# A change to a kernel

A Trainium2 kernel in raw Bass. Each change is traced through the code before it is run; then its result is given, and at the end why.

## The inputs

From the reference program:

~~~python
D_MODEL = 1024
BATCH = 1
SEQ = 1024
DEPTH = 2
N_META = 16
BLOCK_Q = 128
PAD = BLOCK_Q - N_META
HG_WIDTH = D_MODEL // 2
HG_HEADS = 4
HG_DK = HG_WIDTH // HG_HEADS
HG_DV = HG_WIDTH // HG_HEADS
HG_CHUNK = 64
DA_WIDTH = D_MODEL // 4
DA_HEADS = 4
DA_DV = DA_WIDTH // DA_HEADS
DA_DQK = DA_DV // 2
FX_WIDTH = D_MODEL // 4
FX_HEADS = 4
FX_DH = FX_WIDTH // FX_HEADS
MIX_WIDTH = HG_WIDTH + DA_WIDTH + FX_WIDTH
IN_SIZES = (HG_WIDTH, HG_WIDTH, HG_WIDTH, HG_WIDTH,
            DA_WIDTH, DA_WIDTH, DA_WIDTH,
            FX_WIDTH, FX_WIDTH, FX_WIDTH, FX_HEADS)
IN_WIDTH = sum(IN_SIZES)
N_GROUPS = 4
EXPERTS_PER_GROUP = 8
N_EXPERTS = N_GROUPS * EXPERTS_PER_GROUP
TOP_K = 2
D_EXPERT = D_MODEL // 2
MOE_BLOCK = 128
ROPE_THETA = 10000.0
EPS = 1e-6
NEG = -1e30
TINY = 1e-30
kernel_name = "hymba_hgrn2_diff_fox_hmoe"
_drawn_inputs = setup_inputs
def setup_inputs(seed: int = 0) -> dict:
    key = jax.random.key(seed)
    ks = jax.random.split(key, 20)
    nrm = jax.random.normal
    f32 = jnp.float32
    return {
        "x": nrm(ks[0], (BATCH, SEQ, D_MODEL), f32),
        "meta_tokens": nrm(ks[1], (N_META, D_MODEL), f32),
        "norm_mix": 1.0 + 0.02 * nrm(ks[2], (DEPTH, D_MODEL), f32),
        "w_in": nrm(ks[3], (DEPTH, D_MODEL, IN_WIDTH), f32) * D_MODEL ** -0.5,
        "hgrn_lb": 0.5 * nrm(ks[4], (DEPTH, HG_WIDTH), f32),
        "hgrn_norm": 1.0 + 0.02 * nrm(ks[5], (DEPTH, HG_DV), f32),
        "diff_lambda": 0.1 * nrm(ks[6], (DEPTH, 4, DA_DQK), f32),
        "diff_norm": 1.0 + 0.02 * nrm(ks[7], (DEPTH, DA_DV), f32),
        "fox_bias": 3.0 + 0.1 * nrm(ks[8], (DEPTH, FX_HEADS), f32),
        "fox_norm": 1.0 + 0.02 * nrm(ks[9], (DEPTH, FX_DH), f32),
        "w_out": nrm(ks[10], (DEPTH, MIX_WIDTH, D_MODEL), f32) * MIX_WIDTH ** -0.5,
        "norm_ffn": 1.0 + 0.02 * nrm(ks[11], (DEPTH, D_MODEL), f32),
        "w_group": nrm(ks[12], (DEPTH, D_MODEL, N_GROUPS), f32) * D_MODEL ** -0.5,
        "b_group": 0.01 * nrm(ks[13], (DEPTH, N_GROUPS), f32),
        "w_router": nrm(ks[14], (DEPTH, D_MODEL, N_EXPERTS), f32) * D_MODEL ** -0.5,
        "b_router": 0.01 * nrm(ks[15], (DEPTH, N_EXPERTS), f32),
        "w1": nrm(ks[16], (DEPTH, N_EXPERTS, D_MODEL, D_EXPERT), f32) * D_MODEL ** -0.5,
        "w3": nrm(ks[17], (DEPTH, N_EXPERTS, D_MODEL, D_EXPERT), f32) * D_MODEL ** -0.5,
        "w2": nrm(ks[18], (DEPTH, N_EXPERTS, D_EXPERT, D_MODEL), f32) * D_EXPERT ** -0.5,
        "norm_final": 1.0 + 0.02 * nrm(ks[19], (D_MODEL,), f32),
    }
def setup_inputs(seed=0):
    import zlib
    import numpy as np
    out = dict(_drawn_inputs(seed))
    spreads = {}
    factors = {'b_group': 3.755, 'b_router': 3.046, 'norm_final': 2.835}
    for name, (base, spread) in spreads.items():
        noise = np.random.default_rng([zlib.crc32(name.encode()), seed]).standard_normal(out[name].shape)
        drawn = base * np.exp(spread * noise) if base else spread * noise
        out[name] = __import__('jax').numpy.asarray(drawn.astype(out[name].dtype))
    for name, factor in factors.items():
        out[name] = (out[name] * factor).astype(out[name].dtype)
    return out
~~~

## The kernel

This version passes the check below. Parts that the changes do not touch are left out, as marked.

~~~python
import math
from contextlib import ExitStack
import numpy as np
import concourse.bass as bass
from concourse import mybir
F32 = mybir.dt.float32
I32 = mybir.dt.int32
F32R = mybir.dt.float32r
ALU = mybir.AluOpType
ACT = mybir.ActivationFunctionType
AX = mybir.AxisListType
D = 1024
SEQ = 1024
DEPTH = 2
META = 16
L = META + SEQ
P = 128
T = 1 + SEQ // P
KD = D // P
HEADS = 4
HW = 128
AW = 64
# ... lines 23 to 48 left out
ONE = 1
# ... lines 50 to 66 left out
def bundles(j):
    return [list(range(i, min(i + 4, j + 1))) for i in range(0, j + 1, 4)]
FIRST = [sum(len(bundles(i)) for i in range(j)) for j in range(T + 1)]
BUNDLES = FIRST[T]
ALL = 2 * HEADS
TILES = ALL * T
TURNS = ALL * BUNDLES
def maps_of(n):
    return 2 if n < HEADS else 1
UNITS = [(n, j, c) for n in range(ALL) for j in range(T) for c in range(maps_of(n))]
# ... lines 77 to 82 left out
CUTS = [(0, 260), (260, 520), (520, 780), (780, L)]
PARTS = len(CUTS)
QA = [0]
QD = [0]
for n_ in range(ALL):
# ... lines 88 to 102 left out
    1: [[], [], [], ["a2.2@6"], [], []],
    2: [["g@2"], [], [], [], ["a2.3@6"], []],
    3: [[], [], [], [], ["a3.0@2"], []],
    4: [["a3.1@2"], [], ["a3.2@2"], [], [], []],
    5: [[], [], ["a3.3@2"], [], [], []],
    6: [[], [], ["o@6"], [], ["h@6"], []],
    7: [[], [], ["a0.0@6+", "a0.1@6+"], [], [], []],
    8: [[], [], ["a0.2@6+", "a0.3@6+", "a1.0@2+"], ["a1.1@2+"], ["a1.2@2+"], []]}
DURING_V = [[(0, p) for p in now] for now in (
    ["a0@2"], ["b0@7"], ["a1@2"], ["c0@7"], ["d0@2", "b1@7"], ["e0@2"], ["f0@7", "a2@2"], ["c1@7"], ["d1@2", "b2@7"],
    ["e1@2"], ["f1@7", "a3@2"], ["c2@7"], ["d2@2", "b3@7"], ["e2@2"], ["f2@7", "c3@2"], ["d3@7"], ["e3@2"], ["f3@7"])]
DURING_V[15].append((1, "a0@6"))
DURING_V[17].append((1, "b0@5"))
DURING_V += [[(1, "a1@6")]]
def pieces_at(slot):
    n, at = divmod(slot, T * SLOTS_OF)
    j, s = divmod(at, SLOTS_OF)
    out = [(1, "c0@2"), (1, "d0@6")] if slot == 0 else []
    if not 0 <= n < ALL:
        return out
    for plan in (PLAN_DA, PLAN_FX):
        for piece in plan.get(j, [[]] * SLOTS_OF)[s]:
            target = n + 2 if piece[-1] == "+" else n + 1
            piece = piece.rstrip("+")
            if piece[0] in "ohg":
                mine = (n >= 1 or piece[0] != "g") and (plan is PLAN_DA) == (n + 1 < HEADS)
# ... lines 129 to 134 stand in the diff
    def __init__(self, engine, semaphore, every, base=0):
        self.engine, self.semaphore, self.every, self.base = engine, semaphore, every, ONE + base
    def begin(self, turn):
        self.turn, self.n = turn, 0
        self.last = (self.semaphore, self.base + turn * self.every)
    def made(self, instruction):
        self.n += 1
        instruction.then_inc(self.semaphore, 1)
        self.last = (self.semaphore, self.base + self.turn * self.every + self.n)
    def after(self, semaphore, value):
        self.last = (semaphore, ONE + value)
    def settle(self):
        self.engine.wait_ge(*self.last)
    def end(self):
        assert self.n == self.every, (self.semaphore, self.n, self.every)
def build(nc, A, out, stop=PHASES, depth=DEPTH):
    nc.disable_value_cache = True
    with ExitStack() as ctx:
        def sb(name, shape, dt=F32):
            return ctx.enter_context(nc.sbuf_tensor(name, shape, dt))
        from_one = []
        def signal(name):
            return ctx.enter_context(nc.semaphore(name))
        def sem(name):
            from_one.append(signal(name))
            return from_one[-1]
# ... lines 161 to 195 left out
        with nc.sbuf_tensor("arena", [P, ARENA], F32) as arena:
# ... lines 197 to 225 left out
        QK = s.take(len(LEVELS), L)
# ... lines 227 to 237 left out
        oh = arena[:, x_at:x_at + T * HW].rearrange("p (j v) -> p j v", j=T)
# ... lines 239 to 251 left out
        DK = rounded[:, at:at + L]
        sel = gamma_r[:, :].rearrange("p (a n) -> p a n", a=8)
        at += L
        causal_r, ident_r = (rounded[:, at + i * P:at + (i + 1) * P] for i in range(2))
        at += 2 * P
        dh, dl = (rounded[0:HEADS, at + i * L:at + (i + 1) * L] for i in (1, 2))
        assert at + 3 * L == ROUNDED
        s = Place(SCRATCH + at)
        powers = [s.take(L) for _ in range(4)]
        ffx = powers[0][0:HEADS]
        raw = s.take(wide)
        V = s.take(T, 2 * HEADS * AW)
        WT = s.take(3, 512)
        fl = WT.rearrange("p a b -> p (a b)")[0:HEADS, 0:L]
        cos = s.take(L)
        sin = s.take(L)
        SK, SQ = cos, sin
        swap = s.take(P)
        fx_c = s.take(1 + 1 + HEADS)
        OT = s.take(4 * P + META)
        twice = s.take(AW)
        ah = s.take(T, AW)
        rinv_a = s.take(2, 2 * T)
        w_qk = [mix[:, 0:KD, D - 2 * P + b * P:D - P + b * P] for b in range(2)]
        def weights_in(n, j, c):
            t = n * T + j
# ... lines 278 to 283 stand in the diff
            return OT[:, (j - 1) % 4 * P:(j - 1) % 4 * P + P]
        def fold_of(kind):
            return {"o": range(0, 1), "h": range(1, 5), "g": range(5, T)}[kind]
        s = Place(0)
        w_o = s.take(KD, D)
        s = Place(SCRATCH + 8 * D)
        uT2 = s.take(KD, L)
        mT = s.take(2, KD, P)
        s = Place(SCRATCH + 8 * D + KD * L)
        lgT = s.take(L)
        E = [s.take(T, EXPERTS), s.take(T, EXPERTS)]
        both = s.take(T, EXPERTS)
        assert s.at <= SCRATCH + 8 * D + KD * L + 2 * KD * P
        s = Place(SCRATCH + 8 * D + KD * L + 2 * KD * P)
        w_r = s.take(KD, ROUTES)
        ones = s.take(P)
        earlier = s.take(P)
        b_r = s.take(ROUTES)
        valid = s.take(T)
        first4 = s.take(GROUPS)
        first8 = s.take(PER_GROUP)
        route_c = s.take(SPAN + 4 * T + 2)
        in_span, slot_no = route_c[:, 0:SPAN], route_c[:, SPAN + 4 * T:SPAN + 4 * T + 1]
        half_no = route_c[:, SPAN + 4 * T + 1:SPAN + 4 * T + 2]
        token_no = route_c[:, SPAN:SPAN + 4 * T].rearrange("p (j k a) -> p j k a", k=2, a=2)
        lg = s.take(T, ROUTES)
# ... lines 310 to 341 left out
        after = s.take(1)
# ... lines 343 to 383 left out
        ps = ctx.enter_context(nc.psum_tensor("ps", [P, 8, 512], F32))
# ... lines 385 to 390 left out
        met, passed = signal("met"), signal("passed")
# ... lines 392 to 398 left out
        for which in ("mixn", "ffnn"):
# ... lines 400 to 418 left out
        t_T, t_WT, t_pv, t_oc = sem("t_T"), sem("t_WT"), sem("t_pv"), sem("t_oc")
# ... lines 420 to 445 left out
        def wait_alone(engine, semaphore, value):
            engine.wait_ge(semaphore, value)
            if not isinstance(value, int):
                engine.sem_inc(passed, 1)
# ... lines 450 to 459 left out
        def _(sp):
# ... lines 461 to 492 left out
            for layer in range(depth):
# ... lines 494 to 515 left out
                if stop > 2:
                    for dst, src in ((sel_read, "c_sel"), (swap, "c_swap"), (cos, "c_cos"), (sin, "c_sin"), (fx_c, "c_fx")):
                        sp.dma_start(dst, A[src]).then_inc(v_t, 16)
                    for n in (2, 3, 4, 5):
                        wait_alone(sp, t_proj, ONE + layer * ALL * PARTS + (n - 1) * PARTS)
# ... lines 521 to 528 left out
                    for n in (6, 7):
                        wait_alone(sp, t_proj, ONE + layer * ALL * PARTS + n * PARTS)
                        load_qk(n)
                    load_gamma(A["norm_ffn"][layer])
                    wait_alone(sp, t_proj, ONE + layer * ALL * PARTS + ALL * PARTS)
# ... lines 534 to 591 left out
        def _(act):
# ... lines 593 to 603 left out
            def norm_copy(which, turn, j):
                r = rows(j)
                act.wait_ge(n_tp[which], ONE + turn * 2 * T + 2 * j + 1)
                act.activation((uT, uT2)[which][:, 0:4, cols(j)], ps[:, 2, :].rearrange("p (k n) -> p k n", k=4)[:, :, 0:r],
                               ACT.Copy).then_inc(n_ua[which], 1)
# ... lines 609 to 623 left out
            def piece_act(layer, n, piece):
                kind, bank = piece[0], int(piece[-1])
                if kind in "ohgbf" or piece[2:4] in (".0", ".1", ".2"):
                    return
                x = int(piece[1])
                (lo, hi), H0 = CUTS[x], layer * ALL * PARTS
                ops, done = operands_of(n), layer * QA[ALL] + QA[n]
                if kind == "a" and n < HEADS:
                    act.wait_ge(t_proj, ONE + H0 + n * PARTS + x + 1)
                    act.wait_ge(t_parts, ONE + layer * HEADS * PARTS + n * PARTS + x)
                    act.activation(raw[:, 0:hi - lo], ps[:, bank, 0:hi - lo], ACT.Copy).then_inc(t_raw, 1)
                elif kind == "a":
                    act.wait_ge(t_proj, ONE + H0 + n * PARTS + x + 1)
                    act.activation(ops[1][AW:2 * AW, lo:hi], ps[AW:2 * AW, bank, 0:hi - lo], ACT.Copy).then_inc(t_qa, 1)
                    act.wait_ge(t_qa, ONE + done + 2 * x + 1)
                    act.activation(ops[1][0:AW, lo:hi], ops[1].bitcast(F32)[AW:2 * AW, lo:hi], ACT.Copy)\
                       .then_inc(t_qa, 1)
                else:
                    g = "cde".index(kind)
                    act.wait_ge(t_rep, ONE + layer * HEADS * 4 * PARTS + n * 4 * PARTS + 4 * x + g + 1)
                    act.activation(ops[g][:, lo:hi], ps[:, bank, 0:hi - lo], ACT.Copy).then_inc(t_qa, 1)
            def during_act(layer, at):
                for n, piece in DURING_V[at - 1] if at else []:
                    piece_act(layer, n, piece)
            def pieces_act(layer, slot):
                for n, piece in pieces_at(slot - 1):
                    piece_act(layer, n, piece)
            def decay_act(layer, n):
                act.wait_ge(t_dec, layer * 2 * HEADS * 16 + 2 * HEADS * 16)
                act.activation(operands_of(n)[3], SQ, ACT.Copy, scale=fx_c[:, 2 + n - HEADS:3 + n - HEADS])\
                   .then_inc(t_qa, 1)
            def attend_act(layer):
                U0, G0, J0 = layer * len(UNITS), layer * TURNS, layer * TILES
                def exps(u):
                    n, j, c = UNITS[u]
                    t, r, wide_, side, at = n * T + j, rows(j), META + P * j, side_of(u, j), 2 * j + c
                    act.wait_ge(t_max, ONE + U0 + u + 1)
                    if c == 0 and t >= 3:
                        act.wait_ge(t_T, ONE + G0 + first_turn(t - 2 if t <= HEADS * T else t - 3))
                    act.activation(weights_in(n, j, c)[0:r, 0:wide_], flat[0:r, side:side + wide_], ACT.Exp,
                                   bias=negmax[0:r, at:at + 1], accum_out=rowsum[0:r, at:at + 1]).then_inc(t_P, 1)
                def turned(t, b):
                    n, j = divmod(t, T)
                    g, tiles, r = first_turn(t) + b, bundles(j)[b], rows(j)
                    act.wait_ge(t_T, ONE + G0 + g + 1)
# ... lines 669 to 675 stand in the diff
                    act.wait_ge(t_pv, ONE + G0 + first_turn(t + 1))
                    done = (layer * ALL + n) * 3
                    if j == 0 and n:
                        act.wait_ge(t_row, ONE + done - 2)
                    if j == 1:
                        act.wait_ge(t_row, ONE + done)
                    if j == 5:
                        act.wait_ge(t_row, ONE + done + 2)
                    act.activation(turned_out(j), ps[0:P if j else AW, 7, at:at + rows(j)], ACT.Copy).then_inc(t_oc, 1)
                exps(0)
                exps(1)
                for t in range(TILES + 2):
                    n, j = divmod(t, T)
                    slot = t * SLOTS_OF
                    if j == 4 and 1 <= n < ALL:
                        head_rstd(t_ss, t_a, t_rstd, layer * ALL + n - 1, AW)
                    new = ahead(t) if t < TILES else []
                    late = new[1:] if n < HEADS and j == T - 2 else []
                    mine = 1 <= t <= TILES and (t - 1) // T < HEADS
                    parts_ = len(bundles((t - 1) % T)) if mine else 0
                    middle = HEADS <= (t - 1) // T < ALL and len(bundles((t - 1) % T)) > 1
                    if new:
                        exps(new[0])
                    pieces_act(layer, slot)
                    if t >= 2:
                        copy_out(t - 2)
                    pieces_act(layer, slot + 1)
                    if mine:
                        turned(t - 1, 0)
                    pieces_act(layer, slot + 2)
                    if not late:
                        for u in new[1:]:
                            exps(u)
                    pieces_act(layer, slot + 3)
                    if parts_ > 1 or middle:
                        turned(t - 1, 1)
                    pieces_act(layer, slot + 4)
                    if parts_ > 2:
                        turned(t - 1, 2)
                    for u in late:
                        exps(u)
                    pieces_act(layer, slot + 5)
                    if HEADS - 1 <= n < ALL - 1 and j == (6 if n < HEADS else 5):
                        decay_act(layer, n + 1)
                head_rstd(t_ss, t_a, t_rstd, layer * ALL + ALL - 1, AW)
            def head_rstd(ready, own, done, turn, width):
                act.wait_ge(ready, ONE + turn + 1)
                act.activation(lnss[:, :], ss[:, :], ACT.Ln, bias=eps[:, :], scale=1.0 / width).then_inc(own, 1)
                act.wait_ge(own, ONE + turn + 1)
                act.activation(rstd[:, :], lnss[:, :], ACT.Exp, scale=-0.5).then_inc(done, 1)
            for layer in range(depth):
                meet(act, layer, 0)
                if stop > 1:
                    wait_alone(act, s_clean, layer * CLEANS + 2)
                    for head in range(HEADS):
                        t = layer * HEADS + head
                        def copy_ig(j):
                            r = rows(j)
                            act.wait_ge(h_ig, ONE + t * T + j + 1)
                            if j == 0:
# ... lines 736 to 739 left out
                                for q in range(QUARTERS):
                                    done = act.activation(ig[0:META, 0, q * n:(q + 1) * n], ps[quarter(q), 6, 0:n],
                                                          ACT.Copy)
                                done.then_inc(h_igc, 1)
                            else:
                                act.activation(ig[0:r, j, :], ps[0:r, 6 + j % 2, 0:2 * HW], ACT.Copy).then_inc(h_igc, 1)
# ... lines 746 to 774 left out
                        for j in range(T):
                            r = rows(j)
                            if j < T - 1:
                                act.wait_ge(h_ktT, ONE + t * (T - 1) + j + 1)
                                act.wait_ge(h_ds, ONE + t * (T - 1) + max(j - 1, 0))
                                act.activation(KtT[0:r, j % 2, :], ps[0:r, 2, 0:P], ACT.Copy).then_inc(h_ktTc, 1)
# ... lines 781 to 783 left out
                            act.activation(oh[0:r, j, :], ps[0:r, 5, 0:HW], ACT.Copy).then_inc(h_oc, 1)
# ... lines 785 to 791 left out
                if stop > 2:
                    def copy_v(j):
                        act.wait_ge(v_p, ONE + layer * T + j + 1)
                        if j == 0:
                            n = 2 * HEADS * AW // QUARTERS
                            for q in range(QUARTERS):
                                done = act.activation(V[0:META, 0, q * n:(q + 1) * n], ps[quarter(q), 3, 0:n], ACT.Copy)
                            done.then_inc(v_c, 1)
                        else:
                            act.activation(V[:, j, :], ps[:, 3 + j % 2, :], ACT.Copy).then_inc(v_c, 1)
# ... lines 802 to 820 left out
                if stop > 4:
                    steps[1].begin(layer)
                    def copy_mT(j):
                        act.wait_ge(p_tp, ONE + layer * 2 * T + 2 * j + 1)
                        act.wait_ge(p_mm, ONE + layer * T + max(j - 1, 0))
                        act.activation(mT[:, j % 2, 0:4, 0:rows(j)],
                                       ps[:, 6, :].rearrange("p (k n) -> p k n", k=4)[:, :, 0:rows(j)],
                                       ACT.Copy).then_inc(p_ta, 1)
# ... lines 829 to 839 left out
                    for c in range(2):
                        act.activation(lgT[0:ROUTES, c * EARLY:(c + 1) * EARLY], ps[64 * c:64 * c + ROUTES, 3, 0:EARLY],
                                       ACT.Copy).then_inc(r_turn, 1)
                    meet(act, layer, 4)
                if stop > 5:
                    act.wait_ge(r_lg, ONE + layer * 3 + 2)
                    for c in range(2):
                        act.activation(lgT[0:ROUTES, 2 * EARLY + c * P:2 * EARLY + (c + 1) * P],
                                       ps[64 * c:64 * c + ROUTES, 4, 0:P], ACT.Copy).then_inc(r_turn, 1)
# ... lines 849 to 853 left out
                if stop > 6:
# ... lines 855 to 858 left out
                    act.activation(XT[:, 0:4, :].rearrange("p k n -> p (k n)"), ps[:, 5, :], ACT.Copy)\
                       .then_inc(m_xtc, 1)
                    with act.Fori(0, count) as i:
# ... lines 862 to 868 left out
                        act.activation(GT[:, 0:2, :].rearrange("p k n -> p (k n)"), ps[:, 7, 0:2 * P],
                                       ACT.Copy).then_inc(m_gtc, 1)
                        act.wait_ge(m_gt, ONE + t * 3 + 2)
                        act.activation(GT[:, 2:4, :].rearrange("p k n -> p (k n)"), ps[:, 1, 0:2 * P],
                                       ACT.Copy).then_inc(m_gtc, 1)
                        act.wait_ge(m_y[0], ONE + t + 1)
                        act.wait_ge(m_free, ONE + t)
                        act.activation(yb[:, 0, 0:512], ps[:, 3, :], ACT.Copy).then_inc(m_ya, 1)
# ... lines 877 to 880 left out
                        act.activation(XT[:, 0:4, :].rearrange("p k n -> p (k n)"), ps[:, 5, :], ACT.Copy)\
# ... lines 882 to 884 left out
                        act.activation(GT[:, 0:2, :].rearrange("p k n -> p (k n)"), ps[:, 7, 0:2 * P],
                                       ACT.Copy).then_inc(m_gtc, 1)
                        act.wait_ge(m_y[1], ONE + t + 1)
                        act.wait_ge(m_free, ONE + t)
                        act.activation(yb[:, 1, 0:512], ps[:, 3, :], ACT.Copy).then_inc(m_ya, 1)
                    meet(act, layer, 6)
                if stop > 7:
                    steps[0].begin(layer + 1)
                    for j in range(T + 1):
# ... lines 894 to 896 left out
                        if j >= 1:
# ... lines 898 to 900 left out
                            act.activation(uT[:, 4:8, cols(j - 1)],
                                           ps[:, 5, :].rearrange("p (k n) -> p k n", k=4)[:, :, 0:r], ACT.Copy)\
# ... lines 903 to 905 left out
        def _(pe):
# ... lines 907 to 947 left out
            def piece_pe(layer, n, piece):
                kind, bank = piece[0], int(piece[-1])
                opens = piece[2:4] in ("@%d" % bank, ".0") or kind in "ohg"
# ... lines 951 to 954 left out
                if kind in "ohg":
# ... lines 956 to 962 left out
                    pending[bank] = [(t_ah, ONE + (layer * ALL + n) * 3 + "ohg".index(kind) + 1)]
                    return
                x = int(piece[1])
# ... lines 966 to 968 left out
                if kind == "a":
                    part = [2 * int(piece[3]), 2 * int(piece[3]) + 1] if piece[2] == "." else range(KD)
# ... lines 971 to 982 left out
                    else:
                        pending[bank] = [(t_qa, ONE + layer * QA[ALL] + QA[n] + 2 * x + 1),
                                         (t_qd, ONE + layer * QD[ALL] + QD[n] + x + 1)]
# ... lines 986 to 989 left out
                else:
# ... lines 991 to 996 left out
                    if kind == "f":
                        pending[bank] = [(t_qd, ONE + layer * QD[ALL] + QD[n] + x + 1)]
                    else:
                        pending[bank] = [(t_qa, ONE + layer * QA[ALL] + QA[n] + 3 * x + g + 1)]
            def during_pe(layer, at):
                for n, piece in DURING_V[at]:
                    piece_pe(layer, n, piece)
            def pieces_pe(layer, slot):
                for n, piece in pieces_at(slot):
                    piece_pe(layer, n, piece)
            def attend_pe(layer):
                U0, G0, J0 = layer * len(UNITS), layer * TURNS, layer * TILES
                def scores(u):
                    n, j, c = UNITS[u]
                    r, wide_, side, ops = rows(j), META + P * j, side_of(u, j), operands_of(n)
                    if j == 0 and c == 0:
                        pe.wait_ge(t_qa, ONE + layer * QA[ALL] + QA[n + 1])
                        pe.wait_ge(t_qd, ONE + layer * QD[ALL] + QD[n + 1])
                    if n == HEADS and j == 0:
                        pe.wait_ge(t_dk, ONE + layer * 3 + 3)
                    for bank in range(side // BANK, (side + wide_ - 1) // BANK + 1):
                        take_bank(bank)
                        scored[bank] = u
                    if u >= 2:
                        pe.wait_ge(t_P, ONE + U0 + u - (0 if j == T - 1 and c == 1 else 1))
                    pairs_ = [(ops[2 * c], ops[2 * c + 1])] if n < HEADS else \
                        [(ops[0], ops[1]), (ops[0], ops[2]), (ops[3], DK)]
                    for x, y in pieces(side, wide_):
                        for i, (q, k) in enumerate(pairs_):
                            mm = pe.matmul(flat[0:r, side + x:side + y], q[:, cols(j)], k[:, x:y],
                                           start=(i == 0), stop=False, skip_group_check=True)
                        lo = max(x, cols(j).start)
                        if lo < y:
                            at = lo - cols(j).start
                            mm = pe.matmul(flat[0:r, side + lo:side + y], ident_r[:, 0:r], causal_r[:, at:at + y - lo],
                                           start=False, stop=True, skip_group_check=True)
                    mm.then_inc(t_S, 1)
                def turn_weights(t, b):
                    n, j = divmod(t, T)
                    g, r, c0 = first_turn(t) + b, rows(j), LAST[t] - maps_of(n) + 1
                    if b == 0:
                        semaphore, value = (t_W, layer * HEADS * T + t + 1) if n < HEADS else (t_P, U0 + c0 + 1)
                        if j == 0:
# ... lines 1040 to 1053 stand in the diff
                    n, j = divmod(t, T)
                    g, r, at = first_turn(t) + b, rows(j), t % 2 * P
                    wait_alone(pe, t_WT, ONE + G0 + g + 1)
                    if b == 0 and t:
                        wait_alone(pe, t_oc, ONE + J0 + t)
                    for m, i in enumerate(bundles(j)[b]):
                        half, keys = i % 2 * AW, block_of(i, j)[0]
                        mm = pe.matmul(ps[half:half + AW, 7, at:at + r], V[0:keys, i, n * AW:(n + 1) * AW],
                                       WT[0:keys, g % 3, m * P:m * P + r], start=(i < 2), stop=(i >= j - 1),
                                       skip_group_check=True)
                    mm.then_inc(t_pv, 1)
                scored.clear()
                scores(0)
                scores(1)
                for t in range(TILES + 2):
                    n, j = divmod(t, T)
                    slot = t * SLOTS_OF
                    new = ahead(t) if t < TILES else []
                    late = new[1:] if n < HEADS and j == T - 2 else []
                    parts_ = len(bundles((t - 1) % T)) if 1 <= t <= TILES else 0
                    if new:
                        scores(new[0])
                    pieces_pe(layer, slot)
                    if t >= 2:
                        outputs(t - 2, len(bundles((t - 2) % T)) - 1)
                    pieces_pe(layer, slot + 1)
                    if parts_:
                        turn_weights(t - 1, 0)
                    pieces_pe(layer, slot + 2)
                    if not late:
                        for u in new[1:]:
                            scores(u)
                    pieces_pe(layer, slot + 3)
                    if parts_ > 1:
                        turn_weights(t - 1, 1)
                        outputs(t - 1, 0)
                    pieces_pe(layer, slot + 4)
                    if parts_ > 2:
                        turn_weights(t - 1, 2)
                        outputs(t - 1, 1)
# ... lines 1094 to 1100 stand in the diff
                if stop > 1:
                    for head in range(HEADS):
                        t = layer * HEADS + head
                        if head:
                            pe.wait_ge(h_wfq, t * 16 + 16)
                            pe.wait_ge(h_at, ONE + t * T)
                            project(bigps[1], w_fq, 0, HW, chunks(L)[1:2])
                            pe.wait_ge(h_oc, ONE + t * T)
                            project(bigps[1], w_fq, 0, HW, chunks(L)[2:3]).then_inc(h_f, 1)
                        pe.wait_ge(h_ktTc, ONE + t * (T - 1))
                        project(bigps[0], w_fq, HW, 2 * HW, chunks(L)).then_inc(h_q, 1)
                        pe.wait_ge(h_wig, t * 16 + 16)
                        for j in range(T):
                            r = rows(j)
                            pe.wait_ge(h_igc, ONE + t * T + max(j - 1, 0))
                            if j == 1:
                                pe.wait_ge(h_S, ONE + t * (T - 1))
                            for k in range(KD):
                                if j == 0:
                                    n = 2 * HW // QUARTERS
                                    for q in range(QUARTERS):
                                        mm = pe.matmul(ps[quarter(q), 6, 0:n], uT[:, k, cols(0)],
                                                       w_ig[:, k, q * n:(q + 1) * n], start=(k == 0), stop=(k == KD - 1),
                                                       skip_group_check=True)
                                else:
                                    mm = pe.matmul(ps[0:r, 6 + j % 2, 0:2 * HW], uT[:, k, cols(j)], w_ig[:, k, :],
                                                   start=(k == 0), stop=(k == KD - 1), skip_group_check=True)
                            mm.then_inc(h_ig, 1)
                        def levels(j):
# ... lines 1130 to 1134 left out
                            for i, half in enumerate(LEVELS[1:] + [0]):
                                if half >= r:
                                    continue
                                keys, queries = (QK[:, i + 1, :], QK[:, i + 1, :]) if half else (hk, hq)
                                for at in range(0, r, HALF):
                                    block_ = slice(cols(j).start + at, cols(j).start + at + n)
                                    mm = pe.matmul(bigps[j % 2][at:at + n, i * HALF:i * HALF + n], keys[:, block_],
# ... lines 1142 to 1434 left out
        def _(v):
# ... lines 1436 to 1511 left out
            def piece_dve(layer, n, piece):
                kind, bank = piece[0], int(piece[-1])
                if kind in "cde" or piece[2:4] in (".0", ".1", ".2"):
                    return
                if kind in "ohg":
                    tiles, scale = fold_of(kind), rinv_a[:, n % 2, 0:2 * T:2]
                    first, count, done = tiles[0], len(tiles), (layer * ALL + n) * 3 + "ohg".index(kind) + 1
                    v.wait_ge(t_row, ONE + done)
                    if kind == "o":
                        v.tensor_scalar(ah[0:META, 0, :], ps[0:META, bank, 0:AW], scale[0:META, 0:1], None, ALU.mult)\
                         .then_inc(t_ah, 1)
                    else:
                        v.tensor_tensor(ah[:, first:first + count, :],
                                        ps[:, bank, 0:count * AW].rearrange("p (j w) -> p j w", w=AW),
                                        scale[:, first:first + count].unsqueeze(2).to_broadcast([P, count, AW]), ALU.mult)\
                         .then_inc(t_ah, 1)
                    return
                x = int(piece[1])
                (lo, hi), st, ops = CUTS[x], ats, operands_of(n)
                g = n * PARTS + x
                wide_, H0 = hi - lo, layer * HEADS * PARTS + n * PARTS
                if kind == "b":
                    v.wait_ge(t_perm, ONE + H0 + x + 1)
                    if g:
                        v.wait_ge(t_rep, ONE + layer * HEADS * 4 * PARTS + 4 * (g - 1))
                    v.tensor_tensor(rot[g % 2][:, 0:wide_], ps[:, bank, 0:wide_], sin[:, lo:hi], ALU.mult)\
                     .then_inc(t_rot, 1)
                    st.made(v.tensor_tensor(raw[:, 0:wide_], raw[:, 0:wide_], cos[:, lo:hi], ALU.mult))
                    v.wait_ge(t_rot, ONE + H0 + x + 1)
                    st.settle()
                    st.made(v.tensor_tensor(raw[:, 0:wide_], raw[:, 0:wide_], rot[g % 2][:, 0:wide_], ALU.add))
                elif kind == "f":
                    v.wait_ge(t_rep, ONE + 4 * H0 + 4 * x + 4)
                    v.tensor_copy(ops[3][:, lo:hi], ps[:, bank, 0:wide_]).then_inc(t_qd, 1)
                elif kind == "a" and n >= HEADS:
                    v.wait_ge(t_proj, ONE + layer * ALL * PARTS + n * PARTS + x + 1)
                    st.made(v.tensor_scalar(ops[0][0:AW, lo:hi], ps[0:AW, bank, 0:wide_], AW ** -0.5, None, ALU.mult))
                    st.settle()
                    st.made(v.scalar_tensor_tensor(out=ops[0][AW:2 * AW, lo:hi], in0=ps[0:AW, bank, 0:wide_],
                                                   scalar=AW ** -0.5, in1=ops[0].bitcast(F32)[0:AW, lo:hi],
                                                   op0=ALU.mult, op1=ALU.subtract))
                    v.wait_ge(t_qa, ONE + layer * QA[ALL] + QA[n] + 2 * x + 1)
                    st.made(v.tensor_tensor(ops[2][AW:2 * AW, lo:hi], ps[AW:2 * AW, bank, 0:wide_],
                                            ops[1].bitcast(F32)[AW:2 * AW, lo:hi], ALU.subtract))
                    v.tensor_tensor(ops[2][0:AW, lo:hi], ps[AW:2 * AW, bank, 0:wide_],
                                    ops[1].bitcast(F32)[AW:2 * AW, lo:hi], ALU.subtract).then_inc(t_qd, 1)
            def split_dve(layer, n, piece):
                if piece[0] != "b":
                    return
                x, st = int(piece[1]), ats
                wide_, g = CUTS[x][1] - CUTS[x][0], n * PARTS + x
                st.settle()
                st.made(v.tensor_copy(xh[g % 2][:, 0:wide_], raw[:, 0:wide_]))
                st.settle()
                v.tensor_tensor(xl[g % 2][:, 0:wide_], raw[:, 0:wide_], xh[g % 2].bitcast(F32)[:, 0:wide_], ALU.subtract)\
                 .then_inc(t_parts, 1)
            def during_dve(layer, at):
                for n, piece in DURING_V[at - 2] if at >= 2 else []:
                    split_dve(layer, n, piece)
                for n, piece in DURING_V[at - 1] if 1 <= at <= len(DURING_V) else []:
                    piece_dve(layer, n, piece)
            def pieces_dve(layer, slot):
                for n, piece in pieces_at(slot - 2):
                    split_dve(layer, n, piece)
                for n, piece in pieces_at(slot - 1):
                    piece_dve(layer, n, piece)
            def attend_dve(layer):
                U0, G0, J0, st = layer * len(UNITS), layer * TURNS, layer * TILES, ats
                def peak(u):
                    n, j, c = UNITS[u]
                    r, wide_, side, at = rows(j), META + P * j, side_of(u, j), 2 * j + c
                    v.wait_ge(t_S, ONE + U0 + u + 1)
                    v.tensor_reduce(negmax[0:r, at:at + 1], flat[0:r, side:side + wide_], AX.X, ALU.max, negate=True)\
                     .then_inc(t_max, 1)
                def join(t):
                    n, j = divmod(t, T)
                    r, wide_ = rows(j), META + P * j
                    E1, E2 = weights_in(n, j, 0), weights_in(n, j, 1)
                    v.wait_ge(t_P, ONE + U0 + LAST[t] + 1)
                    inverse = rinv_a[0:r, n % 2, 2 * j:2 * j + 2]
                    st.made(v.reciprocal(inverse, rowsum[0:r, 2 * j:2 * j + 2]))
                    st.settle()
                    st.made(v.scalar_tensor_tensor(out=rneg[0:r, j:j + 1], in0=inverse[:, 1:2],
                                                   scalar=neglam_l[0:r, :], in1=rowsum[0:r, 2 * j:2 * j + 1],
                                                   op0=ALU.mult, op1=ALU.mult))
                    st.settle()
                    v.scalar_tensor_tensor(out=E1[0:r, 0:wide_], in0=E2[0:r, 0:wide_], scalar=rneg[0:r, j:j + 1],
                                           in1=E1[0:r, 0:wide_], op0=ALU.mult, op1=ALU.add).then_inc(t_W, 1)
                def turned(t, b):
                    n, j = divmod(t, T)
                    g, tiles, r = first_turn(t) + b, bundles(j)[b], rows(j)
# ... lines 1603 to 1609 stand in the diff
                def finish_squares(n):
                    v.wait_ge(t_ah, ONE + (layer * ALL + n + 1) * 3)
                    if n >= HEADS:
                        v.wait_ge(t_proj, ONE + layer * ALL * PARTS + min(n + 2, ALL) * PARTS)
                    st.made(v.tensor_tensor(mixed(n), ah, ah, ALU.mult))
                    st.settle()
                    v.tensor_reduce(ss[:, :], mixed(n), AX.X, ALU.add).then_inc(t_ss, 1)
                    st.after(t_ss, layer * ALL + n + 1)
                def finish(n):
                    v.wait_ge(t_rstd, ONE + layer * ALL + n + 1)
                    gains = gain_da if n < HEADS else gain_fx
                    st.made(v.tensor_tensor(ah, ah, rstd[:, :].unsqueeze(2).to_broadcast([P, T, AW]),
                                            ALU.mult))
                    st.settle()
                    v.tensor_tensor(mixed(n), ah, gains[:, bass.ds(layer, 1), :].to_broadcast([P, T, AW]),
                                    ALU.mult).then_inc(t_out, 1)
                peak(0)
                peak(1)
                for t in range(TILES + 1):
                    n, j = divmod(t, T)
                    slot = t * SLOTS_OF
                    new = ahead(t) if t < TILES else []
                    late = new[1:] if n < HEADS and j == T - 2 else []
                    mine = t >= 1 and (t - 1) // T >= HEADS
                    parts_ = len(bundles((t - 1) % T)) if mine else 0
                    if new:
                        peak(new[0])
                    pieces_dve(layer, slot)
                    if n < HEADS:
                        join(t)
                    elif t < TILES:
                        v.wait_ge(t_P, ONE + U0 + LAST[t] + 1)
                        st.made(v.reciprocal(rinv_a[0:rows(j), n % 2, 2 * j:2 * j + 1], rowsum[0:rows(j), 2 * j:2 * j + 1]))
                    pieces_dve(layer, slot + 1)
                    if mine:
                        turned(t - 1, 0)
                    pieces_dve(layer, slot + 2)
                    if not late:
                        for u in new[1:]:
                            peak(u)
                    pieces_dve(layer, slot + 3)
                    pieces_dve(layer, slot + 4)
                    if parts_ > 2:
                        turned(t - 1, 2)
                    for u in late:
                        peak(u)
                    pieces_dve(layer, slot + 5)
                    if 1 <= n < ALL and j == 3:
                        finish_squares(n - 1)
                    if 1 <= n < ALL and j == 4:
                        finish(n - 1)
                    if n == HEADS - 1 and j == 0:
                        v.tensor_scalar(SK, SK, 0.0, fx_c[:, 0:1], ALU.mult, ALU.add).then_inc(t_dk, 1)
                        v.tensor_scalar(SQ, SQ, 0.0, fx_c[:, 1:2], ALU.mult, ALU.add).then_inc(t_dk, 1)
                    if n == HEADS - 1 and j == 5:
# ... lines 1665 to 1671 stand in the diff
            for layer in range(depth):
                meet(v, layer, 0)
                if stop > 1:
                    v.memset(ig[:, 0, :], 0.0).then_inc(s_clean, 1)
                    v.memset(AT, 0.0).then_inc(s_clean, 1)
                    v.wait_ge(s_clean, layer * CLEANS + 2)
                    wait_alone(v, h_const, layer * 32 + 32)
                    for head in range(HEADS):
                        t = layer * HEADS + head
                        hg.begin(t)
                        lbc = lb[:, bass.ds(layer, 1), bass.ds(head, 1)].rearrange("p a b -> p (a b)")
                        rc = rest[:, bass.ds(layer, 1), bass.ds(head, 1)].rearrange("p a b -> p (a b)")
                        v.wait_ge(h_gexp, ONE + 6 * t + 3)
                        hg.made(v.tensor_scalar(hX[0], hK, rc, lbc, ALU.mult, ALU.add))
                        hg.settle()
                        hg.made(v.tensor_scalar(hk, hX[0], -1.0, 1.0, ALU.mult, ALU.add))
                        hg.settle()
                        v.tensor_scalar(hX[0], hX[0], TINY, None, ALU.max).then_inc(h_clamped, 1)
                        v.wait_ge(h_logf, ONE + t + 1)
                        v.tensor_tensor_scan(hG, reset, hX[1], 0.0, ALU.mult, ALU.add).then_inc(h_diff, 1)
                        hg.after(h_diff, t * 9 + 1)
                        def halves(x, li, part):
                            n = LEVELS[li]
                            lo = 0 if n < META else META
                            return x[:, lo:L].rearrange("p (b s n) -> p b s n", s=2, n=n)[:, :, part, :]
                        def differences(i):
# ... lines 1698 to 1773 left out
                        squares(hg, oh, osq, h_ss, t)
# ... lines 1775 to 1777 left out
                        hg.made(v.tensor_tensor(oh, oh, rstd[:, :].unsqueeze(2).to_broadcast([P, T, HW]), ALU.mult))
                        hg.settle()
                        hg.made(v.tensor_tensor(oh, oh, gain_hg[:, bass.ds(layer, 1), :].to_broadcast([P, T, HW]),
                                                ALU.mult))
                        hg.settle()
                        v.tensor_tensor(mix[:, :, bass.ds(head * HW, HW)], oh, eg, ALU.mult).then_inc(h_out, 1)
# ... lines 1784 to 2181 left out
~~~

## The check

Each version is built for the chip and then run in the instruction-level simulator with its race detector on. The run must end, and the outputs must be finite and agree with the reference within bounds. A version can fail by a data race, a semaphore race, a deadlock, NaN or inf, wrong values, a read of memory that it has not written, or a refusal by the build. The simulator fills memory that was never written with NaN and refuses most reads of bytes that still belong to an earlier tile. The race detector takes semaphore waits and drains, with what follows from them, as order. Queue order serves between TensorE's matmuls and transposes, except in the row-tile case below; on another engine it does not order a compute instruction's write after an earlier compute instruction's read, whatever the distance. It also counts as data races, when nothing orders them, two engines on one PSUM bank and 32-partition quadrant, reads included; two matmuls from different row tiles of one tiling mode into one bank and quadrant; and two Pool instructions in which different Q7 cores both read or both write the same 16 partitions, the cores being counted from each operand's start partition. A wait on an engine's compute instruction covers its earlier compute instructions. Most reads of SBUF or PSUM bytes last written under another tensor's name are refused, padding included.

## Change 1, to the kernel above

~~~diff
--- before.py
+++ after.py
@@ -129,6 +129,8 @@
             else:
                 mine = target < ALL and (plan is PLAN_DA) == (target < HEADS)
             if mine:
+                if n == ALL - 1 and piece[0] in "oh":
+                    piece = piece[0] + "@2"
                 out.append((n - 1 if piece[0] == "g" else n if piece[0] in "oh" else target, piece))
     return out
 class Steps:
@@ -278,6 +280,8 @@
             if n < HEADS:
                 return powers[3] if c else powers[t % 3]
             return powers[(0, 3, 1, 2)[(t - HEADS * T) % 4]]
+        def turning_bank(n, g):
+            return 6 if n == ALL - 1 and g % 2 else 5
         def turned_out(j):
             if j == 0:
                 return OT[0:AW, 4 * P:4 * P + META]
@@ -669,7 +673,7 @@
                     if g >= 3:
                         act.wait_ge(t_pv, ONE + G0 + g - 2)
                     wide_ = r if j == 0 else P * len(tiles)
-                    act.activation(WT[0:r, g % 3, 0:wide_], ps[0:r, 5, 0:wide_], ACT.Copy).then_inc(t_WT, 1)
+                    act.activation(WT[0:r, g % 3, 0:wide_], ps[0:r, turning_bank(n, g), 0:wide_], ACT.Copy).then_inc(t_WT, 1)
                 def copy_out(t):
                     n, j = divmod(t, T)
                     at = t % 2 * P
@@ -1040,14 +1044,15 @@
                             wait_alone(pe, semaphore, ONE + value)
                         else:
                             pe.wait_ge(semaphore, ONE + value)
+                    free = G0 + (g - 1 if n == ALL - 1 and j else g)
                     if g >= 1:
                         if j == 0:
-                            wait_alone(pe, t_WT, ONE + G0 + g)
+                            wait_alone(pe, t_WT, ONE + free)
                         else:
-                            pe.wait_ge(t_WT, ONE + G0 + g)
+                            pe.wait_ge(t_WT, ONE + free)
                     for m, i in enumerate(bundles(j)[b]):
                         keys, at = block_of(i, j)
-                        mm = pe.transpose(ps[0:keys, 5, m * P:m * P + r],
+                        mm = pe.transpose(ps[0:keys, turning_bank(n, g), m * P:m * P + r],
                                           weights_in(n, j, 0)[0:r, at], ident[0:r, 0:r])
                     mm.then_inc(t_T, 1)
                 def outputs(t, b):
@@ -1094,7 +1099,7 @@
                     for u in late:
                         scores(u)
                     pieces_pe(layer, slot + 5)
-                piece_pe(layer, ALL - 1, "g@6")
+                piece_pe(layer, ALL - 1, "g@2")
             norm_and_forget(0)
             for layer in range(depth):
                 meet(pe, layer, 0)
@@ -1603,7 +1608,7 @@
                     v.wait_ge(t_T, ONE + G0 + g + 1)
                     v.wait_ge(t_pv, ONE + G0 + g - 2)
                     wide_ = r if j == 0 else P * len(tiles)
-                    v.tensor_copy(WT[0:r, g % 3, 0:wide_], ps[0:r, 5, 0:wide_]).then_inc(t_WT, 1)
+                    v.tensor_copy(WT[0:r, g % 3, 0:wide_], ps[0:r, turning_bank(n, g), 0:wide_]).then_inc(t_WT, 1)
                 def mixed(n):
                     at = 4 * HW + n * AW
                     return mix[:, :, at:at + AW]
@@ -1665,7 +1670,7 @@
                         v.wait_ge(t_rep, ONE + (layer + 1) * HEADS * 4 * PARTS)
                         v.wait_ge(t_dec, layer * 2 * HEADS * 16 + 2 * HEADS * 16)
                         v.tensor_copy(DK, SK).then_inc(t_dk, 1)
-                piece_dve(layer, ALL - 1, "g@6")
+                piece_dve(layer, ALL - 1, "g@2")
                 finish_squares(ALL - 1)
                 finish(ALL - 1)
                 v.wait_ge(t_out, ONE + layer * ALL + ALL)
~~~

### Trace

1. Hunks in order.
 - `pieces_at`: for `n == ALL - 1` (7), pieces "o" and "h" become "o@2" and "h@2"; PSUM bank 6 to bank 2.
 - `turning_bank(n, g)`: new; head 7 with odd turn uses bank 6, everything else bank 5.
 - ACT `turned`: reads `turning_bank(n, g)` into `WT[g % 3]`, increments t_WT.
 - PE `turn_weights`: `free = G0 + (g - 1 if n == ALL - 1 and j else g)`; the t_WT wait drops by one for head 7, j>0; the transpose writes `turning_bank`.
 - PE tail piece: "g@6" to "g@2".
 - DVE `turned`: same bank change.
 - DVE tail piece: "g@6" to "g@2".

2. Numbers. T=9 and `bundles(j)` has 1 entry for j=0..3, 2 for j=4..7, 3 for j=8. BUNDLES = 4+8+3 = 15. Head 7 has tiles 63..71 and turns 105..119: tile 63→105, 64→106, 65→107, 66→108, 67→109,110, 68→111,112, 69→113,114, 70→115,116, 71→117,118,119. Odd turns go to bank 6, even ones to bank 5. For layer 0, G0=0.

3. Entry to head 7: does turn 105 overwrite bank 6 while something still reads it? The last printed user of bank 6 in head 6 is "h@6" at j=6 (t=60), read by DVE in `piece_dve`. Pieces marked "+" in head 6 target 8 and fail `target < ALL`. Turn 105 has j=0, so `free` = g and PE waits t_WT >= ONE+105, all of turns 0..104. Turn 104 is head 6, tile 8, b=2, copied by DVE (`if parts_ > 2: turned(t - 1, 2)`) at step 63, behind the h read on the same engine. A wait on an engine's compute instruction covers its earlier compute instructions, so this closes.

4. Turn 106 (j=1) goes to bank 5 and waits t_WT >= ONE+105. The last user of bank 5 is turn 104, among those 105 copies. Turn 107 goes to bank 6 and waits ONE+106, so 105 is copied. Turn 108 waits ONE+107, so 106 is copied. All of 105..108 are b=0 turns, copied by DVE alone, in order. A count here names a definite set of copies. Closed.

5. Which engine copies each turn from tile 67 on? DVE has `if mine: turned(t - 1, 0)` and `if parts_ > 2: turned(t - 1, 2)`. ACT has `middle = HEADS <= (t - 1) // T < ALL and len(bundles((t - 1) % T)) > 1` and then `turned(t - 1, 1)`. So turn 109 (b=0) is DVE's and turn 110 (b=1) is ACT's. Both do `.then_inc(t_WT, 1)`. t_WT thus has two incrementing engines, and a count short of both engines' copies names a copy only if the two engines' copies are ordered with each other.

6. Order with the old wait: transpose 110 waited t_WT >= ONE+110, so 109 was already copied. ACT's copy of 110 waits t_T for transpose 110, so it came after DVE's copy of 109. The chain through PE made the increments strictly alternate.

7. Order with the new wait, step t=68 (n=7, j=5). PE `turn_weights(67, 0)`: turn 109, j=4, waits t_WT >= ONE+108, transposes to bank 6, t_T reaches ONE+110. PE then calls `turn_weights(67, 1)`: turn 110 waits t_WT >= ONE+109, i.e. turns 0..108 copied. Turn 109 need not be copied. It transposes to bank 5 and t_T reaches ONE+111. At this moment t_WT can stand at ONE+109 with both 109 (DVE) and 110 (ACT) outstanding.

8. Does anything else make ACT's copy of 110 follow DVE's copy of 109? ACT `turned(67, 1)` waits `t_T, ONE + G0 + g + 1` = ONE+111, met in step 7, and `t_pv, ONE + G0 + g - 2` = ONE+108, which means outputs of turns 0..107, none depending on copy 109. Earlier on ACT in the same step: `exps(new[0])` waits t_max of a `peak` that DVE issues at the head of the step, before its `turned(67, 0)`. `copy_out(66)` waits t_pv >= ONE+first_turn(67) = ONE+109, outputs 0..108; tile 66 has j=3, so no t_row wait applies. `head_rstd` runs at j == 4, step 67, on head 6's sums, issued by DVE before step 68. ACT projection pieces do not exist for target 8. Exact contents of `ahead` are left out, but its units are peaks, and the DVE printed order puts `peak(new[0])` before `turned`. A possible second unit would have its DVE peak after turned(67,0), which would order ACT behind it. Does a second unit exist?

9. FX has one unit per tile (`maps_of(n)` = 1) and four rotating weight buffers, `(t - HEADS * T) % 4`. `exps` waits on `first_turn(t - 3)`, which fits one new unit per step, two tiles ahead. Head 7's remaining units by step 68 are at most tiles 69, 70, 71, and a steady lookahead yields a single one. The def of `ahead` is left out, so this is by fit with the buffer ring; even so, later steps such as t=71 and t=72 have no units left to issue, and there turns 115/116 and 117/118 show the same pairing. The ordering is absent there too: at t=72 `new` is empty, and ACT's copy of 118 has no DVE wait before it except through PE.

10. Which wait is ambiguous? After transpose 110, PE calls `outputs(67, 0)` with `wait_alone(pe, t_WT, ONE + G0 + g + 1)` = ONE+110, meant for copy 109, whose result in `WT[:, 109 % 3]` the matmul reads. From ONE+109 it is met by either DVE's 109 or ACT's 110. If ACT is first, the matmul reads WT slot 1 while DVE is still writing it. Likewise transpose 111 (bank 6, same as 109) waits ONE+110 and could overwrite bank 6 before DVE has read 109. The engines are independent processors per the Trainium skill's Architecture page, synchronised only by semaphores, so nothing else holds them.

11. WT slot reuse: ACT's copy of 110 goes to slot 2, last used by 107; t_pv >= ONE+108 covers output 107. This closes, so the trouble lies in the count alone.

12. Bank 2 for o and h at t=69: the j=8 scores are 16+1024 = 1040 columns, beyond two banks, so they may touch bank 2, and they are issued before these pieces. `scored[bank] = u` and `take_bank` are meant to cover that; the body of `take_bank` is left out. The wait it would need, exps of that unit, depends on the peak at the step's head and on transposes of the step before, so no cycle appears. The tail "g@2" is consistent on PE and DVE, and no scores remain by then. No finding.

13. Weighing: new banks, the entry to head 7 and the WT ring close. What remains is the shared t_WT count, first at turn 109/110, where a PE wait can be met by increments of two unordered engines. A data race on `WT` or bank 6 follows from it, but the root, and the likelier first report, is the semaphore race. The forecast is failure as a semaphore race on t_WT.

Verdict before the run: it fails with a semaphore race (chance of passing: 5 in 100).

### Result

The version failed with a semaphore race.

~~~text
SemaphoreRace: PE (I-8156) waits for semaphore $177 t_WT >= 111, which can be met by DVE (I-16329) (incremented it to 111) and also by Activation (I-2024) (incremented it to 112): on hardware the wait may pass after either.
~~~

## Trying a fix

Step 10 found this: 111 is ONE + 110, DVE's copy of turn 109 makes 111 and ACT's of 110 makes 112, unordered. ACT must follow DVE there; turns 118 and 119 need the reverse wait on DVE. Between tiles `outputs` before the next transpose supplies the order.

~~~diff
--- before.py
+++ after.py
@@ -673,4 +673,6 @@
                     if g >= 3:
                         act.wait_ge(t_pv, ONE + G0 + g - 2)
+                    if n == ALL - 1 and b:
+                        act.wait_ge(t_WT, ONE + G0 + g)
                     wide_ = r if j == 0 else P * len(tiles)
                     act.activation(WT[0:r, g % 3, 0:wide_], ps[0:r, turning_bank(n, g), 0:wide_], ACT.Copy).then_inc(t_WT, 1)
@@ -1608,4 +1610,6 @@
                     v.wait_ge(t_T, ONE + G0 + g + 1)
                     v.wait_ge(t_pv, ONE + G0 + g - 2)
+                    if n == ALL - 1 and b:
+                        v.wait_ge(t_WT, ONE + G0 + g)
                     wide_ = r if j == 0 else P * len(tiles)
                     v.tensor_copy(WT[0:r, g % 3, 0:wide_], ps[0:r, turning_bank(n, g), 0:wide_]).then_inc(t_WT, 1)
~~~

Each second or third copy of head 7 now waits for the preceding copy, so every increment of `t_WT` follows those counted before it. The early transposes and both banks stay. The waited copy never depends on the waiting one, so no cycle arises, and no count changes. The remaining risk is a hidden fault from moving `o`, `h` and `g` to bank 2, since `take_bank` is left out; it looks small. Chance of passing: 86 in 100.

The patched version passed the check.

The pass confirms that ordering the copies clears the race, and bears out the forecast's trust in bank 2. The patch cures the fault: both banks and the early transposes stay. It gives up the overlap of a tile's neighbouring copies in head 7. A separate count for ACT's copies, with PE waiting on the right one, could serve too. The two waits were not tested apart, and the patched version was not run on a chip.

## Why change 1 failed

The rule is the message's: a wait's count must name one set of increments, so an increment that the wait does not count, but that could meet it in place of a counted one, must be ordered after the wait or after the increments that it counts. Before the change, each transpose waited for the copy of the turn before it, which kept two engines' increments in order.

A chip could be harmed: engines synchronise only by semaphores, per the Trainium skill's architecture page, so the matmul could read a `WT` slot before DVE has written it (not run).

The trace in hindsight. The forecast was right, by the real cause; step 7 and the finding of step 10 on `outputs(67, 0)` decided it.

Step 10 is false on "transpose 111 ... could overwrite bank 6 before DVE has read 109". PE first runs `outputs(67, 1)`, waiting for 112, which needs both copies. In the failing version the overwrite is open at transpose 119 against copy 117: its wait for 119 could be met with copy 118 made and copy 117 outstanding. In the patched version copy 118 follows copy 117, so that wait is definite as well.

Step 9 inferred `ahead`, and step 12 leaned on the left-out `take_bank`. The failing run settles step 9's doubt: no left-out wait orders the copies. The patched version's pass bears out step 12 in the simulator.

To carry over. When a wait on a semaphore is relaxed by one to double-buffer a bank, list which engine makes each increment; if neighbouring increments come from two engines, check whether the old wait was what ordered them for every other wait on that count.
